# Placement of the V transposes among the projection units in the PE step order of the first block's attention phase

A Trainium2 kernel in raw Bass, reviewed for correctness before it was run.

## The reference

~~~python
import math
import jax, jax.numpy as jnp
from jax import lax
import numpy as np
D_MODEL = 1024
BATCH = 1
SEQ = 1024
DEPTH = 2
CHUNK = 64
N_META = 16
Q_BLOCK = 128
HEAD_DIM = 64
DIFF_WIDTH = D_MODEL // 2
FOX_WIDTH = D_MODEL - DIFF_WIDTH
DIFF_HEADS = DIFF_WIDTH // (2 * HEAD_DIM)
FOX_HEADS = FOX_WIDTH // HEAD_DIM
ROT_DIM = HEAD_DIM // 4
ROPE_THETA = 500000.0
RMS_EPS = 1e-6
SUBLN_EPS = 1e-5
COL_SIZES = (DIFF_WIDTH, DIFF_WIDTH, DIFF_WIDTH, DIFF_WIDTH,
             FOX_WIDTH, FOX_WIDTH, FOX_WIDTH, FOX_HEADS, FOX_WIDTH)
D_IN = 4 * DIFF_WIDTH + 4 * FOX_WIDTH + FOX_HEADS
def rmsnorm(x, gain, eps=RMS_EPS):
    xf = x.astype(jnp.float32)
    y = xf * lax.rsqrt(jnp.mean(xf * xf, axis=-1, keepdims=True) + eps)
    return (y * gain.astype(jnp.float32)).astype(x.dtype)
def partial_rope(t, cos, sin):
    half = ROT_DIM // 2
    t1, t2, tp = t[..., :half], t[..., half:ROT_DIM], t[..., ROT_DIM:]
    cos = cos.astype(t.dtype)
    sin = sin.astype(t.dtype)
    return jnp.concatenate([t1 * cos - t2 * sin, t2 * cos + t1 * sin, tp], axis=-1)
def to_blocks(t, axis):
    shp = t.shape
    nb = shp[axis] // Q_BLOCK
    t = t.reshape(shp[:axis] + (nb, Q_BLOCK) + shp[axis + 1:])
    return jnp.moveaxis(t, axis, 0)
def from_blocks(o):
    o = jnp.moveaxis(o, 0, 2)
    b, h, nb, qb, d = o.shape
    return o.reshape(b, h, nb * qb, d)
def diff_attention(q, k, v, lam, chunk_ids):
    scale = HEAD_DIM ** -0.5
    q_blocks = to_blocks(q, 3)
    cq_blocks = chunk_ids.reshape(-1, Q_BLOCK)
    def step(blk):
        qb, cq = blk
        s = jnp.einsum('bhmqd,bhmkd->bhmqk', qb, k).astype(jnp.float32) * scale
        visible = chunk_ids[None, :] <= cq[:, None]
        s = jnp.where(visible, s, -jnp.inf)
        p = jax.nn.softmax(s, axis=-1)
        a = p[:, :, 0] - lam * p[:, :, 1]
        return jnp.einsum('bhqk,bhkd->bhqd', a.astype(v.dtype), v)
    return from_blocks(lax.map(step, (q_blocks, cq_blocks)))
def forgetting_attention(q, k, v, cum_logf, positions):
    scale = HEAD_DIM ** -0.5
    q_blocks = to_blocks(q, 2)
    c_blocks = jnp.moveaxis(cum_logf.reshape(cum_logf.shape[:2] + (-1, Q_BLOCK)), 2, 0)
    p_blocks = positions.reshape(-1, Q_BLOCK)
    def step(blk):
        qb, cq, pq = blk
        s = jnp.einsum('bhqd,bhkd->bhqk', qb, k).astype(jnp.float32) * scale
        s = s + cq[..., None] - cum_logf[:, :, None, :]
        visible = positions[None, :] <= pq[:, None]
        s = jnp.where(visible, s, -jnp.inf)
        p = jax.nn.softmax(s, axis=-1)
        return jnp.einsum('bhqk,bhkd->bhqd', p.astype(v.dtype), v)
    return from_blocks(lax.map(step, (q_blocks, c_blocks, p_blocks)))
def first_inputs(seed: int = 0) -> dict:
    key = jax.random.key(seed)
    ks = jax.random.split(key, 12)
    f32 = jnp.float32
    return {
        "x": jax.random.normal(ks[0], (BATCH, SEQ, D_MODEL), f32),
        "meta_tokens": jax.random.normal(ks[1], (N_META, D_MODEL), f32),
        "norm_gain": 1.0 + 0.02 * jax.random.normal(ks[2], (DEPTH, D_MODEL), f32),
        "w_in": jax.random.normal(ks[3], (DEPTH, D_MODEL, D_IN), f32) * D_MODEL ** -0.5,
        "forget_bias": 0.1 * jax.random.normal(ks[4], (DEPTH, FOX_HEADS), f32),
        "lambda_q1": 0.1 * jax.random.normal(ks[5], (DEPTH, HEAD_DIM), f32),
        "lambda_k1": 0.1 * jax.random.normal(ks[6], (DEPTH, HEAD_DIM), f32),
        "lambda_q2": 0.1 * jax.random.normal(ks[7], (DEPTH, HEAD_DIM), f32),
        "lambda_k2": 0.1 * jax.random.normal(ks[8], (DEPTH, HEAD_DIM), f32),
        "subln_gain": 1.0 + 0.02 * jax.random.normal(ks[9], (DEPTH, 2 * HEAD_DIM), f32),
        "w_out": jax.random.normal(ks[10], (DEPTH, D_MODEL, D_MODEL), f32) * D_MODEL ** -0.5,
        "final_gain": 1.0 + 0.02 * jax.random.normal(ks[11], (D_MODEL,), f32),
    }
def first_block(x, meta_tokens, norm_gain, w_in, forget_bias, lambda_q1, lambda_k1,
              lambda_q2, lambda_k2, subln_gain, w_out, final_gain):
    b, seq, d = x.shape
    total = N_META + seq
    lp = ((total + Q_BLOCK - 1) // Q_BLOCK) * Q_BLOCK
    meta = jnp.broadcast_to(meta_tokens.astype(x.dtype)[None], (b, N_META, d))
    h = jnp.concatenate([meta, x], axis=1)
    h = jnp.pad(h, ((0, 0), (0, lp - total), (0, 0)))
    positions = jnp.arange(lp, dtype=jnp.int32)
    chunk_ids = jnp.where(positions < N_META, 0, (positions - N_META) // CHUNK + 1)
    inv_freq = 1.0 / (ROPE_THETA ** (jnp.arange(0, ROT_DIM, 2, dtype=jnp.float32) / ROT_DIM))
    ang = positions.astype(jnp.float32)[:, None] * inv_freq[None, :]
    cos = jnp.cos(ang)[None, :, None, None, :]
    sin = jnp.sin(ang)[None, :, None, None, :]
    split_points = [int(v) for v in np.cumsum(COL_SIZES)[:-1]]
    for l in range(DEPTH):
        hn = rmsnorm(h, norm_gain[l])
        proj = hn @ w_in[l]
        dq, dk, dv, dg, fq, fk, fv, ff, fg = jnp.split(proj, split_points, axis=-1)
        dq = partial_rope(dq.reshape(b, lp, DIFF_HEADS, 2, HEAD_DIM), cos, sin)
        dk = partial_rope(dk.reshape(b, lp, DIFF_HEADS, 2, HEAD_DIM), cos, sin)
        dq = jnp.transpose(dq, (0, 2, 3, 1, 4))
        dk = jnp.transpose(dk, (0, 2, 3, 1, 4))
        dv = jnp.transpose(dv.reshape(b, lp, DIFF_HEADS, 2 * HEAD_DIM), (0, 2, 1, 3))
        lam_init = 0.8 - 0.6 * math.exp(-0.3 * l)
        lam = (jnp.exp(jnp.sum(lambda_q1[l].astype(jnp.float32) * lambda_k1[l].astype(jnp.float32)))
               - jnp.exp(jnp.sum(lambda_q2[l].astype(jnp.float32) * lambda_k2[l].astype(jnp.float32)))
               + lam_init)
        do = diff_attention(dq, dk, dv, lam, chunk_ids)
        do = rmsnorm(do, subln_gain[l], SUBLN_EPS) * (1.0 - lam_init)
        do = jnp.transpose(do, (0, 2, 1, 3)).reshape(b, lp, DIFF_WIDTH)
        do = do * jax.nn.silu(dg)
        fq = jnp.transpose(fq.reshape(b, lp, FOX_HEADS, HEAD_DIM), (0, 2, 1, 3))
        fk = jnp.transpose(fk.reshape(b, lp, FOX_HEADS, HEAD_DIM), (0, 2, 1, 3))
        fv = jnp.transpose(fv.reshape(b, lp, FOX_HEADS, HEAD_DIM), (0, 2, 1, 3))
        log_f = jax.nn.log_sigmoid(ff.astype(jnp.float32) + forget_bias[l].astype(jnp.float32))
        cum_logf = jnp.transpose(jnp.cumsum(log_f, axis=1), (0, 2, 1))
        fo = forgetting_attention(fq, fk, fv, cum_logf, positions)
        fo = jnp.transpose(fo, (0, 2, 1, 3)).reshape(b, lp, FOX_WIDTH)
        fo = fo * jax.nn.silu(fg)
        h = h + jnp.concatenate([do, fo], axis=-1) @ w_out[l]
    out = rmsnorm(h, final_gain)
    return out[:, N_META:N_META + seq]
DEPTH_2 = 1
CTX_LEN = 256
GRID_W = 64
RET_W = D_MODEL // 2
RET_HEADS = 4
RET_HEAD_DIM = RET_W // RET_HEADS
FOURIER_W = D_MODEL - RET_W
FOURIER_GROUPS = 4
FOURIER_GROUP_DIM = FOURIER_W // FOURIER_GROUPS
MIX_W = RET_W + FOURIER_W
IN_W = 4 * RET_W + FOURIER_W
D_FF = ((8 * D_MODEL // 3 + 127) // 128) * 128
CONV_WIDTH = 3
CHUNK_2 = 128
ROPE_BASE = 10000.0
NORM_EPS = 1e-6
N_MOD = 6
def rms_norm(x, g):
    xf = x.astype(jnp.float32)
    xf = xf * lax.rsqrt(jnp.mean(xf * xf, axis=-1, keepdims=True) + NORM_EPS)
    return xf.astype(x.dtype) * g
def modulate(h, shift, scale):
    return h * (1 + scale) + shift
def adaln(cond, w, b):
    return jnp.split(jax.nn.silu(cond) @ w + b, N_MOD, axis=-1)
def split_heads(t):
    bsz, length, _ = t.shape
    return t.reshape(bsz, length, RET_HEADS, RET_HEAD_DIM).transpose(0, 2, 1, 3).astype(jnp.float32)
def axial_rope(length):
    t = jnp.arange(length)
    row = (t // GRID_W).astype(jnp.float32)
    col = (t % GRID_W).astype(jnp.float32)
    n_freq = RET_HEAD_DIM // 4
    freqs = ROPE_BASE ** (-jnp.arange(n_freq, dtype=jnp.float32) / n_freq)
    ang = jnp.concatenate([row[:, None] * freqs, col[:, None] * freqs], axis=-1)
    return jnp.cos(ang), jnp.sin(ang)
def apply_rope(t, cos, sin):
    half = RET_HEAD_DIM // 2
    t1, t2 = t[..., :half], t[..., half:]
    return jnp.concatenate([t1 * cos - t2 * sin, t1 * sin + t2 * cos], axis=-1)
def retention_scan(q, k, v, log_gamma, init_state, strict):
    bsz, heads, length, dk = q.shape
    dv = v.shape[-1]
    n_chunks = length // CHUNK_2
    pos = jnp.arange(CHUNK_2, dtype=jnp.float32)
    diff = pos[:, None] - pos[None, :]
    mask = diff > 0 if strict else diff >= 0
    dmask = jnp.where(mask[None], jnp.exp(jnp.where(mask, diff, 0.0)[None] * log_gamma[:, None, None]), 0.0)
    qc = q.reshape(bsz, heads, n_chunks, CHUNK_2, dk)
    kc = k.reshape(bsz, heads, n_chunks, CHUNK_2, dk)
    vc = v.reshape(bsz, heads, n_chunks, CHUNK_2, dv)
    scores = jnp.einsum('bhncd,bhnmd->bhncm', qc, kc) * dmask[:, None]
    intra = jnp.einsum('bhncm,bhnme->bhnce', scores, vc)
    zeta = jnp.exp((CHUNK_2 - 1 - pos)[None, :] * log_gamma[:, None])
    xi = jnp.exp((pos + 1)[None, :] * log_gamma[:, None])
    kv = jnp.einsum('bhnmd,bhnme->nbhde', kc * zeta[None, :, None, :, None], vc)
    chunk_decay = jnp.exp(CHUNK_2 * log_gamma)[None, :, None, None]
    def step(state, kv_i):
        return state * chunk_decay + kv_i, state
    _, prev = lax.scan(step, init_state, kv)
    cross = jnp.einsum('bhncd,nbhde->bhnce', qc * xi[None, :, None, :, None], prev)
    return (intra + cross).reshape(bsz, heads, length, dv)
def context_states(h_ctx, w_in, lg_f, lg_b):
    kv = h_ctx @ w_in[:, RET_W:3 * RET_W]
    k, v = jnp.split(kv, 2, axis=-1)
    k = split_heads(k) * RET_HEAD_DIM ** -0.5
    v = split_heads(v)
    length = k.shape[2]
    m = jnp.arange(length, dtype=jnp.float32)
    w_f = jnp.exp((length - 1 - m)[None, :] * lg_f[:, None])
    w_b = jnp.exp(m[None, :] * lg_b[:, None])
    s_f = jnp.einsum('bhld,hl,bhle->bhde', k, w_f, v)
    s_b = jnp.einsum('bhld,hl,bhle->bhde', k, w_b, v)
    return s_f, s_b
def fourier_mix(f):
    bsz, length, _ = f.shape
    fg = f.reshape(bsz, length, FOURIER_GROUPS, FOURIER_GROUP_DIM).astype(jnp.float32)
    out = jnp.fft.fft2(fg, axes=(1, 3), norm="ortho").real
    return out.reshape(bsz, length, FOURIER_W).astype(f.dtype)
def token_mixer(h, w_in, w_out, lg_f, lg_b, init_f, init_b, rope):
    proj = h @ w_in
    q, k, v, g, f = jnp.split(proj, [RET_W, 2 * RET_W, 3 * RET_W, 4 * RET_W], axis=-1)
    q = split_heads(q)
    k = split_heads(k) * RET_HEAD_DIM ** -0.5
    v = split_heads(v)
    if rope is not None:
        q = apply_rope(q, *rope)
        k = apply_rope(k, *rope)
    o_f = retention_scan(q, k, v, lg_f, init_f, strict=False)
    flip = lambda t: jnp.flip(t, axis=2)
    o_b = flip(retention_scan(flip(q), flip(k), flip(v), lg_b, init_b, strict=True))
    o = o_f + o_b
    o = o * lax.rsqrt(jnp.mean(o * o, axis=-1, keepdims=True) + NORM_EPS)
    bsz, length = h.shape[0], h.shape[1]
    o = o.transpose(0, 2, 1, 3).reshape(bsz, length, RET_W).astype(h.dtype)
    ret = o * jax.nn.silu(g)
    return jnp.concatenate([ret, fourier_mix(f)], axis=-1) @ w_out
def conv_ffn(h, w_up, conv_w, conv_b, w_down, rows):
    bsz, length, _ = h.shape
    u = (h @ w_up).reshape(bsz, rows, length // rows, 2 * D_FF)
    up = jnp.pad(u, ((0, 0), (0, 0), (1, 1), (0, 0)))
    u = up[:, :, :-2] * conv_w[0] + up[:, :, 1:-1] * conv_w[1] + up[:, :, 2:] * conv_w[2] + conv_b
    a, b = jnp.split(u.reshape(bsz, length, 2 * D_FF), 2, axis=-1)
    return (jax.nn.silu(a) * b) @ w_down
def second_inputs(seed: int = 0) -> dict:
    key = jax.random.key(seed)
    ks = jax.random.split(key, 20)
    nrm = lambda k, shape, s: jax.random.normal(k, shape, jnp.float32) * s
    base = 1.0 - 2.0 ** (-5.0 - jnp.arange(RET_HEADS, dtype=jnp.float32))
    logit = jnp.log(base / (1.0 - base))
    return {
        "x": nrm(ks[0], (BATCH, SEQ, D_MODEL), 1.0),
        "c": nrm(ks[1], (BATCH, D_MODEL), 1.0),
        "ctx": nrm(ks[2], (BATCH, CTX_LEN, D_MODEL), 1.0),
        "c_ctx": nrm(ks[3], (D_MODEL,), 1.0),
        "w_ada": nrm(ks[4], (DEPTH_2, D_MODEL, N_MOD * D_MODEL), D_MODEL ** -0.5),
        "b_ada": nrm(ks[5], (DEPTH_2, N_MOD * D_MODEL), 0.02),
        "g_mix_pre": 1.0 + nrm(ks[6], (DEPTH_2, D_MODEL), 0.05),
        "g_mix_post": 1.0 + nrm(ks[7], (DEPTH_2, D_MODEL), 0.05),
        "g_ffn_pre": 1.0 + nrm(ks[8], (DEPTH_2, D_MODEL), 0.05),
        "g_ffn_post": 1.0 + nrm(ks[9], (DEPTH_2, D_MODEL), 0.05),
        "w_in": nrm(ks[10], (DEPTH_2, D_MODEL, IN_W), D_MODEL ** -0.5),
        "ret_decay_fwd": logit[None] + nrm(ks[11], (DEPTH_2, RET_HEADS), 0.1),
        "ret_decay_bwd": logit[None] + nrm(ks[12], (DEPTH_2, RET_HEADS), 0.1),
        "w_out": nrm(ks[13], (DEPTH_2, MIX_W, D_MODEL), MIX_W ** -0.5),
        "w_up": nrm(ks[14], (DEPTH_2, D_MODEL, 2 * D_FF), D_MODEL ** -0.5),
        "conv_w": nrm(ks[15], (DEPTH_2, CONV_WIDTH, 2 * D_FF), CONV_WIDTH ** -0.5),
        "conv_b": nrm(ks[16], (DEPTH_2, 2 * D_FF), 0.02),
        "w_down": nrm(ks[17], (DEPTH_2, D_FF, D_MODEL), D_FF ** -0.5),
    }
def second_block(x, c, ctx, c_ctx, w_ada, b_ada, g_mix_pre, g_mix_post, g_ffn_pre, g_ffn_post,
              w_in, ret_decay_fwd, ret_decay_bwd, w_out, w_up, conv_w, conv_b, w_down):
    seq_len = x.shape[1]
    rows = seq_len // GRID_W
    rope = axial_rope(seq_len)
    ctx_s = ctx
    for layer in range(DEPTH_2):
        lg_f = jax.nn.log_sigmoid(ret_decay_fwd[layer].astype(jnp.float32))
        lg_b = jax.nn.log_sigmoid(ret_decay_bwd[layer].astype(jnp.float32))
        sh_a, sc_a, gt_a, sh_f, sc_f, gt_f = [m[:, None, :] for m in adaln(c, w_ada[layer], b_ada[layer])]
        csh_a, csc_a, cgt_a, csh_f, csc_f, cgt_f = adaln(c_ctx, w_ada[layer], b_ada[layer])
        h_ctx = modulate(rms_norm(ctx_s, g_mix_pre[layer]), csh_a, csc_a)
        s_f, s_b = context_states(h_ctx, w_in[layer], lg_f, lg_b)
        h_lat = modulate(rms_norm(x, g_mix_pre[layer]), sh_a, sc_a)
        mix = token_mixer(h_lat, w_in[layer], w_out[layer], lg_f, lg_b, s_f, s_b, rope)
        x = x + gt_a * rms_norm(mix, g_mix_post[layer])
        h_ffn = modulate(rms_norm(x, g_ffn_pre[layer]), sh_f, sc_f)
        ffn = conv_ffn(h_ffn, w_up[layer], conv_w[layer], conv_b[layer], w_down[layer], rows)
        x = x + gt_f * rms_norm(ffn, g_ffn_post[layer])
        if layer + 1 < DEPTH_2:
            zero = jnp.zeros_like(s_f)
            mix_c = token_mixer(h_ctx, w_in[layer], w_out[layer], lg_f, lg_b, zero, zero, None)
            ctx_s = ctx_s + cgt_a * rms_norm(mix_c, g_mix_post[layer])
            h_cffn = modulate(rms_norm(ctx_s, g_ffn_pre[layer]), csh_f, csc_f)
            ffn_c = conv_ffn(h_cffn, w_up[layer], conv_w[layer], conv_b[layer], w_down[layer], 1)
            ctx_s = ctx_s + cgt_f * rms_norm(ffn_c, g_ffn_post[layer])
    return x
def setup_inputs(seed=0):
    out = dict(first_inputs(seed))
    for name, value in second_inputs(seed + 1).items():
        if name != "x":
            out[name + "_2"] = value
    return out
def reference(
    x, meta_tokens, norm_gain, w_in, forget_bias, lambda_q1, lambda_k1, lambda_q2, lambda_k2,
    subln_gain, w_out, final_gain, c_2, ctx_2, c_ctx_2, w_ada_2, b_ada_2, g_mix_pre_2,
    g_mix_post_2, g_ffn_pre_2, g_ffn_post_2, w_in_2, ret_decay_fwd_2, ret_decay_bwd_2, w_out_2,
    w_up_2, conv_w_2, conv_b_2, w_down_2,
):
    x = first_block(
        x, meta_tokens, norm_gain, w_in, forget_bias, lambda_q1, lambda_k1, lambda_q2,
        lambda_k2, subln_gain, w_out, final_gain,
    )
    return second_block(
        x, c_2, ctx_2, c_ctx_2, w_ada_2, b_ada_2, g_mix_pre_2, g_mix_post_2, g_ffn_pre_2,
        g_ffn_post_2, w_in_2, ret_decay_fwd_2, ret_decay_bwd_2, w_out_2, w_up_2, conv_w_2,
        conv_b_2, w_down_2,
    )
_drawn_inputs = setup_inputs
def setup_inputs(seed=0):
    import zlib
    import numpy as np
    out = dict(_drawn_inputs(seed))
    spreads = {}
    factors = {'forget_bias': 3.333, 'subln_gain': 5.236, 'conv_b_2': 5.707}
    for name, (base, spread) in spreads.items():
        noise = np.random.default_rng([zlib.crc32(name.encode()), seed]).standard_normal(out[name].shape)
        drawn = base * np.exp(spread * noise) if base else spread * noise
        out[name] = __import__('jax').numpy.asarray(drawn.astype(out[name].dtype))
    for name, factor in factors.items():
        out[name] = (out[name] * factor).astype(out[name].dtype)
    return out
~~~

## The kernel before

This version deadlocked:

~~~text
DeadlockException: Deadlock detected!
simulate(): machine quiescent with 26 timeline(s) still parked — deadlock:
  core 0 I-19730: parked on SemWait { wait: SyncWait { sync_type: semaphore, id: 146, ant_name: Some("vt_mm"), wait_mode: sem_ge_imm, wait_value: Some(3), wait_reg: None }, receive_overhead_ns: 8 }
  core 0 I-19732: parked on DeviceAcquire { device: Engine { engine: Activation, component: WAIT_STAGE }, role: OTHER, parts: DeviceParts { mask: 65535, mode: 0 } }
  core 0 I-23465: parked on SemWait { wait: SyncWait { sync_type: semaphore, id: 146, ant_name: Some("vt_mm"), wait_mode: sem_ge_imm, wait_value: Some(3), wait_reg: None }, receive_overhead_ns: 7 }
  core 0 I-23467: parked on DeviceAcquire { device: Engine { engine: DVE, component: WAIT_STAGE }, role: OTHER, parts: DeviceParts { mask: 65535, mode: 0 } }
  core 0 I-23469: parked on DeviceAcquire { device: Engine { engine: DVE, component: WAIT_STAGE }, role: OTHER, parts: DeviceParts { mask: 65535, mode: 0 } }
  core 0 I-23471: parked on DeviceAcquire { device: Engine { engine: DVE, component: WAIT_STAGE }, role: OTHER, parts: DeviceParts { mask: 65535, mode: 0 } }
  core 0 I-23473: parked on DeviceAcquire { device: Engine { engine: DVE, component: WAIT_STAGE }, role: OTHER, parts: DeviceParts { mask: 65535, mode: 0 } }
  core 0 I-23474: parked on DeviceAcquire { device: Engine { engine: DVE, component: WAIT_STAGE }, role: OTHER, parts: DeviceParts { mask: 65535, mode: 0 } }
[cut]
~~~

Parts that the change does not touch are left out, as marked.

~~~python
from contextlib import ExitStack
import numpy as np
import concourse.bass as bass
from concourse import mybir
F32 = mybir.dt.float32
F32R = mybir.dt.float32r
ALU = mybir.AluOpType
ACT = mybir.ActivationFunctionType
AX = mybir.AxisListType
SEQ = 1024
NM = 16
L = SEQ + NM
D = 1024
KT = 8
CH = [(0, 352), (352, 344), (696, 344)]
CH2 = [(0, 512), (512, 512)]
LAM_INIT = [0.8 - 0.6 * float(np.exp(-0.3 * l)) for l in range(2)]
NEG = -1e30
DFF = 2816
FT = DFF // 128
HD = float(128 ** -0.5)
class Count:
# ... lines 23 to 40 left out
    def __init__(self):
        self.freed = [None] * 8
        self.place = {}
        self.taken = [0] * 8
    def take(self, key, freed_by, among, but=None):
        return self.hold(key, freed_by, min((b for b in among if b != but), key=lambda b: self.taken[b]))
    def hold(self, key, freed_by, b):
        before, self.freed[b] = self.freed[b], freed_by
        self.place[key] = b
        self.taken[b] = max(self.taken) + 1
        return b, before
def pieces(a, b, step=512):
    out = []
    while a < b:
        e = min(b, (a // step + 1) * step)
        out.append((a, e))
        a = e
    return out
def wslice(w, c, n=128):
    return w[:, c:c + n].rearrange("(k p) n -> p k n", p=128)
def build(nc, A, S, O):
    ctx = ExitStack()
    with ctx:
        def sb(name, shape, dt=F32):
            return ctx.enter_context(nc.sbuf_tensor(name, shape, dt))
        counts = []
        def count(name):
            c = Count(ctx.enter_context(nc.semaphore(name)))
            counts.append(c)
            return c
        def f(x):
            return x.bitcast(F32)
        PS = ctx.enter_context(nc.psum_tensor("PS", [128, 8, 512], F32))
        PSf = PS[:, :, :].rearrange("p a b -> p (a b)")
        AH = sb("AH", [128, KT, L], F32R)
        AL = sb("AL", [128, KT, L], F32R)
        W32 = sb("W32", [128, 2, 1024])
        WH = sb("WH", [128, 2, 1024], F32R)
        WL = sb("WL", [128, 2, 1024], F32R)
        ident = sb("ident", [128, 128])[:, :]
        ones = sb("ones", [128, 128])[:, :]
        SM = sb("SM", [128, 64])[:, :]
        COLS = sb("COLS", [128, 96])[:, :]
        with ExitStack() as first_block:
            def own(name, shape, dt=F32):
                return first_block.enter_context(nc.sbuf_tensor(name, shape, dt))
            QH, QL, KH, KL = (own(n, [128, 2, L], F32R) for n in ("QH", "QL", "KH", "KL"))
            V = own("V", [128, 2, 9, 128])[:, :, :, :]
            cosT, sinT = own("cosT", [128, L])[:, :], own("sinT", [128, L])[:, :]
            rotm = own("rotm", [128, 128])[:, :]
            selr = own("selr", [128, 8, 128], F32R)
            C2 = own("C2", [128, L], F32R)
            eyer = own("eyer", [128, 2, 128], F32R)
            maskr = own("maskr", [128, 3, 128], F32R)
            GT, OTt, TMP, FIN = (own(n, [128, L])[:, :] for n in ("GT", "OTt", "TMP", "FIN"))
            T2 = own("T2", [128, 2, 352])[:, :, :]
            CS, CT = own("CS", [128, 8, 2])[:, :, :], own("CT", [128, 8, 2])[:, :, :]
            ST = own("ST", [128, 8, 8])[:, :, :]
            top = own("top", [128, 4 * L + 2 * 9 * 256])
        P = top[:, 0:4 * L].rearrange("p (a b) -> p a b", a=4)
        PT = top[:, 4 * L:].rearrange("p (s t n) -> p s t n", s=2, t=9)
        HT = top[:, 0:8192].rearrange("p (a b) -> p a b", a=8)
        ADB = V[:, 0, 0:8, :].rearrange("p (a t) n -> p a (t n)", a=2)
        HM = OTt[:, 0:1024]
        JK = TMP[:, 0:1024]
        FG = FIN[:, 0:1024]
        XC = [cosT[:, 0:1024], sinT[:, 0:1024]]
        LB = SM[:, 0:2]
        RSTD = SM[:, 8:26]
        G1 = SM[:, 30:54].rearrange("p (a k) -> p a k", a=3)
        LG = SM[:, 54:62]
        B1 = COLS[:, 32:56].rearrange("p (a k) -> p a k", a=3)
        hs, os_, xs, ada = S["hs"], S["os"], S["xs"], S["ada"]
        RW = 28848
        R = sb("R", [128, RW])
        at = [0]
        def carve(n):
            v = R[:, at[0]:at[0] + n]
            at[0] += n
            assert at[0] <= RW, at[0]
            return v
        def c3(a, b):
            return carve(a * b).rearrange("p (a b) -> p a b", a=a)
        AD = c3(32, 2)
        K2 = carve(24)
        RW_ = c3(8, 512)
        GQ = carve(16).rearrange("p (a k) -> p a k", a=2)
        at[0] = 0
        SC = c3(4, 256)
        XI = carve(1024).rearrange("p (h d c) -> p h d c", h=4, d=2)
        DM = c3(4, 128)
        ZE = c3(8, 4)
        keep = at[0]
        TBc = c3(2, 512)
        KC, VC = c3(2, 512), c3(2, 512)
        TT = carve(256)
        DEC = carve(8 + 4 * 128 + 256)
        E1, E2 = carve(128), carve(128)
        at[0] = keep
        CO, SI = carve(1024), carve(1024)
        Q2, K2h, GH, OH = carve(1024), carve(1024), carve(1024), carve(1024)
        T1, T2b = c3(2, 512), c3(2, 512)
        VM, KM = c3(8, 128), c3(8, 128)
        VZ = c3(8, 256)
        PV = c3(8, 256)
        QX = c3(2, 1024)
        SS = c3(8, 128)
        T3, T4 = c3(2, 512), c3(2, 512)
        at[0] = keep
        FTt = c3(4, 1024)
        CD = carve(256)
        MX = c3(8, 1024)
        GA = carve(1024)
        XL = c3(4, 1024)
        JF = carve(1024)
        TBf = c3(2, 512)
        AHf = AH[:, :, :].rearrange("p a b -> p (a b)")[:, 0:8192].rearrange("p (m g c) -> p m g c", m=8, g=4)
        ALf = AL[:, :, :].rearrange("p a b -> p (a b)")[:, 0:8192].rearrange("p (m g c) -> p m g c", m=8, g=4)
        at[0] = 0
        CW = carve(4 * 44).rearrange("p (a b) -> p a b", a=4)
        CV, CU, TH = c3(2, 1024), c3(2, 1024), c3(2, 1024)
        G = c3(FT, 1024)
        GAf, XLf, Jf, J2f = G[:, 8, :], G[:, 9:17, :], CU[:, 0, :], CU[:, 1, :]
        PLAN, WI = [], {}
        def weight(key, src, split=True):
            WI[key] = len(PLAN)
            PLAN.append((src, split))
        def ada_weights(i0):
            for i in range(i0, i0 + 4):
                for kk in range(4):
                    weight(("ada", i, kk), A["w_ada_2"][0][256 * kk:256 * kk + 256, 512 * i:512 * i + 512]
                           .rearrange("(k p) n -> p k n", p=128), False)
        def out_weights(name, w):
            for q in range(4):
                for kk in range(2):
                    weight((name, q, kk), w[512 * kk:512 * kk + 512, 256 * q:256 * q + 256]
                           .rearrange("(k p) n -> p k n", p=128))
        COL = {"q": (0, 2048), "k": (512, 2560), "v": (1024, 3072), "g": (1536, 3592)}
        SLICES = [[(0, "q"), (0, "k"), (0, "v")]]
        for g in range(3):
            SLICES.append([(g + 1, "q"), (g + 1, "k"), (g, "g"), (g + 1, "v")])
        SLICES.append([(4, "q"), (4, "k"), (3, "g")])
        for g in range(4, 7):
            SLICES.append([(g, "v"), (g, "g"), (g + 1, "q"), (g + 1, "k")])
        SLICES.append([(7, "v"), (7, "g")])
        ada_weights(0)
        for l in range(2):
            weight((l, "ff"), wslice(A["w_in"][l], 3584))
            for window in SLICES:
                for g, kind in window:
                    weight((l, g, kind), wslice(A["w_in"][l], COL[kind][g // 4] + 128 * (g % 4)))
            out_weights(("out", l), A["w_out"][l])
            ada_weights(4 * l + 4)
        w2 = A["w_in_2"][0]
        out_weights("ctx", w2[:, 512:1536])
        for h in range(4):
            for i, kind in enumerate("qkvg"):
                weight(("mix", h, kind), wslice(w2, 512 * i + 128 * h))
        for g in range(4):
            weight(("fou", g), wslice(w2, 2048 + 128 * g))
        for j in range(16):
            weight(("dft", j), A["k_dft"][:, 1024 * j:1024 * j + 1024].rearrange("p (a b) -> p a b", a=1))
        out_weights("out2", A["w_out_2"][0])
        for j in range(FT):
            for ab in range(2):
                weight(("up", j, ab), wslice(A["w_up_2"][0], DFF * ab + 128 * j))
        for half in range(2):
            for k in range(0, FT, 2):
                weight(("down", half, k), A["w_down_2"][0][128 * k:128 * k + 256, 512 * half:512 * half + 512]
                       .rearrange("(k p) n -> p k n", p=128))
        SPLITS = [w for w, (_, split) in enumerate(PLAN) if split]
        TURN = {w: i for i, w in enumerate(SPLITS)}
        def slot32(w):
            return w % 2
        def split_slot(w):
            return TURN[w] % 2
        BLOCKS = [[(6, 7), (4, 5), (2, 3), (0, 1), (8,)], [(6, 7), (4, 5), (2, 3), (0, 1)]]
        def width(j):
            return NM if j == 8 else NM + 128 * (j + 1)
        def region(j, m):
            if j == 7:
                return 1520 * m
            return 1536 * m + (240 if j == 3 else 0)
        def region_banks(j, m):
            a = region(j, m)
            return range(a // 512, (a + width(j) - 1) // 512 + 1)
        def parts(l, g, bi):
            blk = BLOCKS[l][bi]
            tiles = [8] if blk == (8,) else [8] + list(range(blk[1] + 1))
            return [tiles[0:1]] + [tiles[i:i + 2] for i in range(1, len(tiles), 2)]
        def maps(g):
            return range(2) if g >= 4 else range(1)
        TMP_FREED, P_SLOT, P_FREED, ST_SLOT, ST_FREED, PT_SLOT, PT_FREED, PT_SIDE, T2_SLOT = ({} for _ in range(9))
        def projections(l, g, kind):
            steps = [("split", WI[l, g, kind] + 1)]
            for ci in range(3):
                steps += [("unit", g, kind, ci, k) for k in range(KT)]
                if kind in "qk" and g < 4:
                    steps += [("late", n, (what, g, kind, ci)) for n, what in ((2, "rope"), (5, "rope_add"), (9, "rope_end"))]
            if kind == "v":
                steps += [("late", 3 + 3 * quad, ("turn_v", g, quad)) for quad in range(3)]
            return steps
        def attention_steps(l):
            blocks = BLOCKS[l]
            seq = [(g, bi) for g in range(8) for bi in range(len(blocks))]
            groups = [[] for _ in range(8)]
            now = [-1]
            def put(share, *step):
                if step[0] == "scores" and step[2] == 7:
                    now[0] += 1
                groups[now[0]].append((step, share))
            def w(j):
                return width(j) / 1040.0
            def js(g, bi):
                return [(g, j) for j in reversed(blocks[bi])]
            for gj in js(0, 0):
                put(6, "scores", *gj)
                put(3, "exp", *gj)
                put(3, "norm", *gj)
            for i, (g, bi) in enumerate(seq):
                new = js(*seq[i + 1]) if i + 1 < len(seq) else []
                if new:
                    put(1 + 2 * w(new[0][1]), "scores", *new[0])
                turns = [(m, n) for m in maps(g) for n in range(len(parts(l, g, bi)))]
                first_exp = 1 if g < 4 else len(parts(l, g, bi)) - 1
                for k, (m, n) in enumerate(turns):
                    put(1.5, "tr", g, bi, m, n)
                    if k == min(first_exp, len(turns) - 1) and new:
                        put(1, "exp", *new[0])
                if len(new) > 1:
                    put(1 + 3 * w(new[1][1]), "scores", *new[1])
                put(2, "av", g, bi)
                if new:
                    put(1, "norm", *new[0])
                if len(new) > 1:
                    put(2 * w(new[1][1]), "exp", *new[1])
                if bi == len(blocks) - 1:
                    if g < 4:
                        put(4, "fin1", g)
                        put(4, "fin2", g)
                    put(1, "gate", g)
                if len(new) > 1:
                    put(2 + 3 * w(new[1][1]), "norm", *new[1])
            return groups
        def attention_order(l):
            windows = [[st for g, kind in window for st in projections(l, g, kind)] for window in SLICES]
            groups = attention_steps(l)
            steps, late, done = [], [], set()
            def flush(until=None):
                while late and (until or late[0][0] <= 0):
                    st = late.pop(0)[1]
                    steps.append(st)
                    done.add(st)
                    if st == until:
                        return
            def unit(w):
                while w:
                    st = w.pop(0)
                    if st[0] == "late":
                        late.append([st[1], st[2]])
                    else:
                        steps.append(st)
                    if st[0] == "unit":
                        for x in late:
                            x[0] -= 1
                        while w and w[0][0] == "late":
                            late.append([w[0][1], w.pop(0)[2]])
                        flush()
                        return 1
                return 0
            while unit(windows[0]):
                pass
            for g in range(8):
                w = windows[g + 1]
                total = sum(s for _, s in groups[g]) * (0.8 if g == 7 else 1.0)
                n_units = sum(1 for st in w if st[0] == "unit")
                given, shares, reloaded = 0, 0.0, 0
                for step, share in groups[g]:
                    if step[0] == "scores" and step[1] < 4 and ("rope_end", step[1], "k", 2) not in done:
                        flush(("rope_end", step[1], "k", 2))
                    if step[0] == "av" and ("turn_v", step[1], 2) not in done:
                        while w and w[0][0] == "unit" and w[0][2] == "v":
                            given += unit(w)
                        flush(("turn_v", step[1], 2))
                    if step == ("gate", 7):
                        while unit(w):
                            pass
                    steps.append(step)
                    shares += share
                    while given < min(n_units, n_units * shares / total):
                        given += unit(w)
                    if g == 7 and not w and step[0] in ("tr", "av", "norm") and reloaded < 7:
                        steps.append(("reload", reloaded))
                        reloaded += 1
                while unit(w):
                    pass
            flush("all")
            return steps + [("reload", g) for g in range(reloaded, 8)]
        STEPS = [attention_order(l) for l in range(2)]
        side = 0
        for l in range(2):
            n_unit, n_pt, n_tmp = 0, 0, 0
            p_free = [(s, None) for s in range(4)]
            st_freed, pt_freed = [None] * 8, [None] * 2
            tmp = [("ff", (l, "end"))] * 3
            for st in STEPS[l]:
                if st[0] == "scores":
                    for m in range(2):
                        u = (l,) + st[1:] + (m,)
                        ST_SLOT[u], ST_FREED[u] = n_unit % 8, st_freed[n_unit % 8]
                        st_freed[n_unit % 8] = ("normed", u)
                        n_unit += 1
                elif st[0] == "exp":
                    for m in range(2):
                        u = (l,) + st[1:] + (m,)
                        P_SLOT[u], P_FREED[u] = p_free.pop(0)
                elif st[0] == "norm" and st[1] < 4:
                    u = (l,) + st[1:] + (1,)
                    p_free.append((P_SLOT[u], ("normed", u)))
                elif st[0] == "tr":
                    _, g, bi, m, n = st
                    if n == 0:
                        PT_SLOT[l, g, bi, m] = n_pt % 2
                        PT_FREED[l, g, bi, m] = pt_freed[n_pt % 2]
                        pt_freed[n_pt % 2] = ("av_mm", (l, g, bi))
                        n_pt += 1
                    if n == len(parts(l, g, bi)) - 1:
                        for j in reversed(BLOCKS[l][bi]):
                            p_free.append((P_SLOT[l, g, j, m], ("pt_mm", (l, g, bi, m, n))))
                    part = parts(l, g, bi)[n]
                    if part[-1] == BLOCKS[l][bi][-1] and part[0] != 8:
                        PT_SIDE[l, g, bi, m, n] = "both"
                    else:
                        side = (side + 1) % 5
                        PT_SIDE[l, g, bi, m, n] = "dve" if side in (1, 3) else "act"
                elif st[0] == "unit" and st[4] == 7:
                    _, g, kind, ci, _ = st
                    if kind == "v" or (kind in "qk" and g < 4):
                        TMP_FREED[l, g, kind, ci] = tmp[ci]
                        tmp[ci] = ("vt_mm", (l, g, 2)) if kind == "v" else ("qk_lo", (l, g, kind, ci))
                elif st[0] == "rope":
                    T2_SLOT[(l,) + st[1:]] = n_tmp % 2
                    n_tmp += 1
        const_in, tab_in, lam_in, cs_in = count("const_in"), count("tab_in"), count("lam_in"), count("cs_in")
        const_split, set_up, lam_a, lam_v = count("const_split"), count("set_up"), count("lam_a"), count("lam_v")
        w_in = [count(f"w_in{i}") for i in range(2)]
        w_hi, w_lo = count("w_hi"), count("w_lo")
        ada_mm, ada_added, ada_b = count("ada_mm"), count("ada_added"), [count(f"ada_b{i}") for i in range(2)]
        ada_out = [count(f"ada_out{i}") for i in range(2)]
        tile_in = [count(f"tile_in{i}") for i in range(9)]
        squared, mean_sq, logged, rstd = count("squared"), count("mean_sq"), count("logged"), count("rstd")
        scaled, fill_tr, fill_hi, fill_lo, fill_tb = count("scaled"), count("fill_tr"), count("fill_hi"), count("fill_lo"), count("fill_tb")
        gemm_mm, proj_out = count("gemm_mm"), count("proj_out")
        ff, ff_exp = count("ff"), count("ff_exp")
        rope_mm, rope_sin, rope_cos, roped, qk_hi, qk_lo = (count("rope_mm"), count("rope_sin"), count("rope_cos"), count("roped"),
                                                            count("qk_hi"), count("qk_lo"))
        vt_mm, v_turned = count("vt_mm"), count("v_turned")
        gate_tanh, gate_pre, gated = count("gate_tanh"), count("gate_pre"), count("gated")
        score_mm, row_max, exped, inv, normed = [count(f"score_mm{m}") for m in range(2)], count("row_max"), count("exped"), count("inv"), count("normed")
        meta_mm = count("meta_mm")
        pt_mm, pt_act, pt_dve = count("pt_mm"), count("pt_act"), count("pt_dve")
        av_mm, av_out = count("av_mm"), count("av_out")
        fin_sq, fin_mm, fin_ms, fin_log, fin = count("fin_sq"), count("fin_mm"), count("fin_ms"), count("fin_log"), count("fin")
        o_stored, o_in, o_hi, o_lo = count("o_stored"), [count(f"o_in{i}") for i in range(2)], count("o_hi"), count("o_lo")
        out_mm, out_added, out_copied = count("out_mm"), count("out_added"), count("out_copied")
        tile_out = [count(f"tile_out{i}") for i in range(8)]
        fg_in, xc_in, fg_mul = count("fg_in"), [count(f"xc_in{i}") for i in range(2)], count("fg_mul")
        NAMED = {"ff": ff, "qk_lo": qk_lo, "vt_mm": vt_mm, "normed": normed, "pt_mm": pt_mm, "av_mm": av_mm}
        k2_in, gq_in, rw_in, ad_mm = count("k2_in"), count("gq_in"), count("rw_in"), count("ad_mm")
        lg_v, lg_a, ad_out, mod = count("lg_v"), count("lg_a"), count("ad_out"), count("mod")
        dec_in, dec_exp, dm_v, dm_exp = count("dec_in"), count("dec_exp"), count("dm_v"), count("dm_exp")
        kvc_out, tt_v, kvc_mm, sc_out = count("kvc_out"), count("tt_v"), count("kvc_mm"), count("sc_out")
        rope2_in, p_out, rope2, turn_mm, turned = count("rope2_in"), count("p_out"), count("rope2"), count("turn_mm"), count("turned")
        vz_v, kv_mm, state, ret_mm, ss_v, qx_v = count("vz_v"), count("kv_mm"), count("state"), count("ret_mm"), count("ss_v"), count("qx_v")
        o_mm, oh_out, oh_sq, ms_mm, ms_v = count("o_mm"), count("oh_out"), count("oh_sq"), count("ms_mm"), count("ms_v")
        oh_v, oh_stored, tanh2, gate2 = count("oh_v"), count("oh_stored"), count("tanh2"), count("gate2")
        mx_in = [count(f"mx_in{i}") for i in range(4)]
        ga_in, cd_in, ga_v, fo_out = count("ga_in"), count("cd_in"), count("ga_v"), count("fo_out")
        cd_mm, cd_hi, cd_lo, dft_mm, y_hi, y_lo = count("cd_mm"), count("cd_hi"), count("cd_lo"), count("dft_mm"), count("y_hi"), count("y_lo")
        mix_act, mix_dve, mix_v = count("mix_act"), count("mix_dve"), count("mix_v")
        cw_in, conv_a, conv_v, th_a, g_v = count("cw_in"), count("conv_a"), count("conv_v"), count("th_a"), count("g_v")
        g_hi, g_lo = count("g_hi"), count("g_lo")
        down_mm, down_act, down_dve, end_sq, end_v = (count("down_mm"), count("down_act"), count("down_dve"), count("end_sq"),
                                                                        count("end_v"))
        ge_in = count("ge_in")
        banks = Banks()
        ALL, FEW = range(8), (5, 6, 7)
        W_OVER = {}
        def mm(e, out, lhsT, rhs, start, stop):
            return e.matmul(out, lhsT, rhs, start=start, stop=stop, skip_group_check=True)
        def mm3(e, out, wh, wl, xh, xl, start, stop):
            mm(e, out, wh, xh, start, False)
            mm(e, out, wh, xl, False, False)
            return mm(e, out, wl, xh, False, stop)
        def tr(e, out, in_):
            k = in_.shape[0]
            return e.transpose(out, in_, ident[0:k, 0:k])
        def bank(b):
            return PS[:, b, :]
        def tensor_ada(e, i):
            b, free = banks.take(("ada", i), [(ada_added, i)], ALL)
# ... lines 442 to 478 left out
        def tensor_attention(e, l):
# ... lines 480 to 504 left out
            def step_rope(g, kind, ci):
# ... lines 506 to 509 left out
                mm(e, bank(b)[:, 0:n], rotm, TMP[:, c:c + n], True, True).then_inc(*rope_mm.mark(key))
            def step_turn_v(g, quad):
                key = (l, g, quad)
                b = turn_bank(("vt",) + key, (v_turned, key))
                e.wait_ge(*proj_out.at((l, g, "v", 2)))
                for i, t in enumerate(range(4 * quad, min(4 * quad + 4, 9))):
                    cc, n = (NM + 128 * t, 128) if t < 8 else (0, NM)
                    m = tr(e, bank(b)[0:n, 128 * i:128 * i + 128], TMP[:, cc:cc + n])
# ... lines 518 to 603 left out
            def step_fin2(g):
                for ci, (c, n) in enumerate(FIN_CH[l]):
                    b = turn_bank(("fin", l, g, ci), (fin_ms, (l, g, ci)))
                    e.wait_ge(*fin_sq.at((l, g)))
                    mm(e, bank(b)[:, 0:n], ones, FIN[:, c:c + n], True, True).then_inc(*fin_mm.mark((l, g, ci)))
            do = {"unit": step_unit, "rope": step_rope, "turn_v": step_turn_v, "scores": step_scores, "tr": step_tr,
                  "av": step_av, "fin2": step_fin2}
            for st in STEPS[l]:
# ... lines 612 to 806 left out
        N_TILES = [HT[:, t, :] for t in range(8)] + [HM[0:NM, :]]
        FIN_CH = [CH, [(NM, 352), (NM + 352, 336), (NM + 688, 336)]]
        OUT_COLS = [[NM + 128 * t for t in range(8)] + [0], [NM + 128 * t for t in range(8)]]
# ... lines 810 to 1205 left out
        F_OUT = [[(CV if t < 4 else TH)[:, (t // 2) % 2, 512 * (t % 2):512 * (t % 2) + 512] for t in range(8)],
                 [G[:, t, 0:512] for t in range(8)]]
        LAT_BEGIN = [(kvc_mm, (3, 1)), (sc_out, 3), (fill_lo, ("ctx", 0, 7)), (dm_v, 3)]
        MIX_BEGIN = [(fill_tr, ("lat", 4, 7)), (fill_lo, ("lat", 4, 7)), (sc_out, 3)]
        FOU_BEGIN = [(ms_mm, (3, 1)), (oh_v, (3, 1)), (oh_stored, 3), (o_mm, (3, 1))]
        FFN_BEGIN = [(fill_tr, ("ffn", 4, 7)), (fill_lo, ("ffn", 4, 7)), (scaled, ("ffn", 7))]
        def vector(e):
# ... lines 1213 to 1282 left out
            def attention(l):
# ... lines 1284 to 1311 left out
                def step_rope_end(g, kind, ci):
# ... lines 1313 to 1316 left out
                    e.tensor_tensor(lo[:, g % 2, c:c + n], TMP[:, c:c + n], f(hi[:, g % 2, c:c + n]), ALU.subtract).then_inc(*qk_lo.mark(key))
                def step_turn_v(g, quad):
                    vs = g % 2
                    b = banks.place.get(("vt", l, g, quad), 0)
                    e.wait_ge(*vt_mm.at((l, g, quad)))
                    if quad == 0 and g == 0:
                        for i in range(2):
                            e.wait_ge(*ada_out[i].at(4 * l + 2 + i))
                    if quad == 0 and g >= 2:
                        e.wait_ge(*av_mm.at((l, g - 2, len(BLOCKS[l]) - 1)))
                    if quad < 2:
                        e.tensor_copy(V[:, vs, 4 * quad:4 * quad + 4, :], bank(b).rearrange("p (a b) -> p a b", a=4)).then_inc(*v_turned.mark((l, g, quad)))
                    else:
                        e.tensor_copy(V[0:NM, vs, 8, :], bank(b)[0:NM, 0:128]).then_inc(*v_turned.mark((l, g, quad)))
                def step_scores(g, j):
                    rows, W = (NM if j == 8 else 128), width(j)
# ... lines 1333 to 1408 left out
                do = {"split": step_split, "unit": step_unit, "rope": step_rope, "rope_add": step_rope_add, "rope_end": step_rope_end,
                      "turn_v": step_turn_v, "scores": step_scores, "norm": step_norm, "tr": step_tr, "av": step_av, "fin2": step_fin2,
                      "gate": step_gate, "reload": step_reload}
                for st in STEPS[l]:
# ... lines 1413 to 1994 left out
SCRATCH = {"hs": (L, D), "os": (8, 128, L), "xs": (SEQ, D), "ada": (2, 6 * D)}
def kernel(**inputs):
# ... lines 1997 to 2000 left out
    A = {n: nc.dram_tensor(f"in_{n}", a.shape, mybir.dt.from_np(a.dtype), kind="ExternalInput").ap()
         for n, a in arrays.items()}
    S = {n: nc.dram_tensor(f"s_{n}", s, F32, kind="Internal").ap() for n, s in SCRATCH.items()}
    O = {"out": nc.dram_tensor("out_0", (1, SEQ, D), F32, kind="ExternalOutput").ap()}
# ... lines 2005 to 2008 left out
~~~

## The change

The first block interleaves projection matmuls, cut into eight contraction units per column chunk, with attention steps in one static order that the tensor, scalar, vector and gpsimd programs follow. Follow-up work on a finished projection, such as rope and the transposes of V, is queued as "late" steps that come out a set number of units afterwards. The change brings the three V transposes out after 2, 4 and 6 units instead of 3, 6 and 9. They then all finish inside the first chunk of the next projection, before that chunk is evicted into the shared `TMP` buffer.

~~~diff
--- before.py
+++ after.py
@@ -237,9 +237,9 @@
                 steps += [("unit", g, kind, ci, k) for k in range(KT)]
                 if kind in "qk" and g < 4:
                     steps += [("late", n, (what, g, kind, ci)) for n, what in ((2, "rope"), (5, "rope_add"), (9, "rope_end"))]
             if kind == "v":
-                steps += [("late", 3 + 3 * quad, ("turn_v", g, quad)) for quad in range(3)]
+                steps += [("late", 2 + 2 * quad, ("turn_v", g, quad)) for quad in range(3)]
             return steps
         def attention_steps(l):
             blocks = BLOCKS[l]
             seq = [(g, bi) for g in range(8) for bi in range(len(blocks))]
~~~

## The check

The check is the build for the chip, then a run in the instruction-level simulator with its race detector on. The run must end, and the outputs must be finite and agree with the reference within bounds. The ways it can end:

A. it passes
B. a data race: two accesses to the same memory (SBUF, PSUM or DRAM) that nothing orders, a PSUM bank conflict among them
C. a semaphore race: a wait that different increments can meet, or an increment or clear that is not ordered with a wait and can change what the wait sees
D. deadlock or hang: instructions wait on each other for ever, whether the build finds the cycle, the simulator stops, or the run times out
E. NaN or inf turns up in an output or on the way
F. wrong values: finite, but they differ from the reference by more than the check allows
G. a read of memory that was never written or still holds another tile's data, or an access out of bounds
H. the build refuses the kernel: no space, an operand or instruction that the hardware rules do not allow, or a check of the builder such as low-precision accumulation
I. the chip stops the program with an error

## The review, before the run

**What the old hang was.** `tmp[ci] = ("vt_mm", (l, g, 2)) if kind == "v"` makes the next writer of `TMP` chunk `ci` wait for the third V transpose. After `(0, "v")` that writer is `(1, "q", 0)`, evicted at its unit `k == 7`, the 8th unit after V.

With `3 + 3 * quad` the third transpose came after the 9th unit. Unit 9 is `k == 0` of `(1, "q", 1)` and must take a PSUM bank. Scores occupy banks 0 to 4 (`region(7, 1)` is 1520, ending at 2559), which leaves `FEW = (5, 6, 7)`.

Call the unit's bank A; the first two transposes take B and C. The least recently taken bank at unit 9 is then A, held until the eviction. The eviction waits for `vt_mm` 3, and that transpose stands behind unit 9 on the PE. The dump agrees: Activation is parked on `vt_mm` 3 at an eviction, and DVE on the same value, as in `step_turn_v` quad 2.

**The new order.** `unit` decrements the queued entries, then appends new ones, then flushes. After V's last unit the queue holds 2, 4, 6.
- Nothing older blocks the FIFO. The largest earlier delay is 9 (`rope_end`), and V itself supplies 24 units.
- Quad 2 is issued after unit 6, before unit 8 and before the bank request at unit 9.
- With group 0, the total share is about 86 for 96 units. `scores (0, 7)` is followed by 7 units, so all three transposes fall there. Units 8 to 11 follow `exp`.

**Banks in the new order.** Unit bank A is still accumulating when quad 2 asks for a bank. If `turn_bank` could return A, this would hang again. `Banks.take` has the `but` argument for such an exclusion, and the `tr` and `rope` steps need it mid-unit as well. With A excluded the sequence is A, B, C, B. The second B waits for `v_turned` of quad 0, an earlier DVE step. Unit 9 then takes A and waits for an eviction whose `vt_mm` is already issued. This hidden helper deserves the least trust.

**Other V projections.**
- `(1, "v")` before `(2, "q")` and `(2, "v")` before `(3, "q")` have the same shape, as do all three in layer 1. 6 < 8 holds.
- `(3, "v")` is followed by `(4, "q")`, which does not use `TMP`. For g = 4 to 6 the next user is the next V, far later.
- `q` to `k` reuse of `TMP` waits for `qk_lo`, issued 9 units after a chunk and needed 24 units after it. Safe.

**Data hazards.**
- Transposes read `TMP` after `e.wait_ge(*proj_out.at((l, g, "v", 2)))`, the last chunk's eviction. Coming one to three units sooner only shortens slack.
- The `TMP` overwrite waits for quad 2. The PE issues the quads in order, so the reads of quads 0 and 1 are covered.
- V's slot `g % 2` is guarded by `av_mm.at((l, g - 2, ...))`. That `av` lies in group g-1 at the latest, before these steps. `ADB` in slot 0 is guarded by both `ada_out` waits.
- `av` still forces `("turn_v", g, 2)` out. For g = 7 that flush may still occur and keeps the order.
- `TMP_FREED`, `P_SLOT`, `PT_SLOT` and `T2_SLOT` are rebuilt from the new `STEPS`. The attention order feeding P and PT does not change.
- Semaphore counts are the same: three `vt_mm` and three `v_turned` per head. Only positions move.
- Transposes sit in banks other than the open accumulation group. The Trainium skill's PSUM page limits the clearing of written bits to the bank being written, so partial sums survive.
- Shapes and numerics do not change. Quad 2 covers t = 8 only, 16 rows.

**Remaining risk.** The preceding version stopped early in layer 0, so that run proves nothing for the code behind it. The visible waits all point to earlier or equal steps now.

A 75%, B 5%, C 2%, D 9%, E 1%, F 5%, G 1%, H 1%, I 1%.

Forecast: A

## The result

The version passed the check. It also gave the right result on a Trainium2 chip.

## Why

**What decides.** The two versions differ in one line, the delays of the `turn_v` steps. The earlier one deadlocked with two instructions parked on `vt_mm` at value 3. The later one passed the check and gave the right result on a Trainium2 chip. So the place of the V transposes in the step order is what mattered.

**The old order.** Every engine whose lines are printed walks `STEPS[l]`, so one order fixes them all. `unit` lowers the counters of queued steps, then queues the late steps that follow the unit, then calls `flush`. A delay of n therefore means "after the n-th later unit". With `3 + 3 * quad` the transposes came after units 3, 6 and 9 behind V.

The units that follow `(0, "v")` belong to `(1, "q")`. Its chunk 0 ends at unit 8, with `k == 7`. The writer of that chunk into `TMP` must wait for the third transpose: `tmp[ci] = ("vt_mm", (l, g, 2)) if kind == "v"`. In code order this waiter stands at unit 8, and the transpose that raises `vt_mm` to 3 stands on PE behind unit 9, which opens chunk 1.

If PE cannot pass unit 9, or cannot get the transpose's bank, until chunk 0 is evicted, the ring closes. Activation is parked at 3, as such an eviction would be. DVE is parked at the same value, which fits `e.wait_ge(*vt_mm.at((l, g, quad)))` for quad 2.

**The new order.** `2 + 2 * quad` gives units 2, 4 and 6. The third transpose stands before unit 8 in every engine's order. When the chunk 0 eviction waits for `vt_mm`, the increment lies behind no later projection chunk. The same count holds for `(1, "v")` before `(2, "q")`, for `(2, "v")` before `(3, "q")`, and in layer 1. From g = 4 on, `q` and `k` no longer write `TMP`.

**Reading V early enough but not too early.** The PE transposes wait for `e.wait_ge(*proj_out.at((l, g, "v", 2)))`, the last chunk of V, so moving them forward cannot make them read an unfinished `TMP`. The guard on the V slot, `av_mm.at((l, g - 2, len(BLOCKS[l]) - 1))`, names an `av` that is already earlier in the step order.

**Banks.** A transpose now comes out at units 2, 4 and 6, while a unit's accumulation is open. The Trainium skill's PSUM page says that clearing of written bits is confined to the bank written, so a transpose in another bank leaves the partial sums alone. `take` can exclude a bank through `if b != but`. Whether `turn_bank` uses this is not printed; the right values show that no transpose spoiled an open sum in the runs made.

**What a small slip would do.** In the old order, a `TMP` release keyed on an earlier quad would let the chunk 0 eviction overwrite columns 0 to 15 before the third transpose, behind unit 9, reads them; not run. In the new order that transpose stands on PE before the chunk's last unit, whose sum the eviction has to wait for anyway. A third delay above 8 would put that transpose behind unit 9 again, as 9 did; values from 7 up, other than 9, are not run.

**Not settled.** The printed part of the dump does not show where PE stood. Whether it waited for a bank at unit 9, or for the third transpose's own bank, is inference.

## On a chip

The simulator run alone leaves open whether the same order holds under the chip's own timing, and what the written bits in PSUM hold at the start: the skill's PSUM page says they persist from the previous kernel on that core. Here the chip gave the right result, which closes this for the run made; nothing shown says how many runs that was.

## The review in hindsight

The forecast was right. The step that decided it was "Quad 2 is issued after unit 6, before unit 8 and before the bank request at unit 9." It rests on counting how `unit` queues and flushes late steps, and on `tmp[ci] = ("vt_mm", (l, g, 2))`, all of which can be read.

One flaw is real. "The least recently taken bank at unit 9 is then A" and "The dump agrees" present the bank cycle as established. The printed dump shows only Activation and DVE and no PE instruction, so it agrees with a stall of PE at unit 9 or at the third transpose. The sequence A, B, C also presumes that the unit drew from `FEW`. The review did name the unseen choice of bank for the new order as the least trusted place, and kept 9% for D.

## What to carry to other kernels

When follow-up work is queued a number of steps behind its producer, count where the last of it lands against the first step that must wait for it. The release of a shared buffer should stand, in the issuing engine's order, before any request that may need the waiting eviction to finish. After such a shift, check that the moved work still waits for the last write of what it reads, and that it takes a bank other than the one still accumulating.
